# A change to a kernel

A Trainium2 kernel in Tile. Each change is traced through the code before it is run; then its result is given, and at the end why.

## The inputs

From the reference program:

~~~python
D_MODEL = 1024
BATCH = 1
SEQ = 512
DEPTH = 2
HEAD_DIM = 64
N_TOK_HEADS = 12
N_KV_HEADS = 3
GQA_GROUP = N_TOK_HEADS // N_KV_HEADS
N_MEM_HEADS = 4
N_MEM = 256
Q_W = N_TOK_HEADS * HEAD_DIM
KV_W = N_KV_HEADS * HEAD_DIM
QM_W = N_MEM_HEADS * HEAD_DIM
IN_W = Q_W + 2 * KV_W + QM_W
MIX_WIDTH = Q_W + QM_W
D_FF = -(-8 * D_MODEL // (3 * 256)) * 256
N_MIXERS = 3
BLOCK = 128
A_RADIUS = 128
C_GROUPS = ((128, 1), (512, 4), (2048, 16))
ROPE_THETA = 500000.0
ROPE_DIMS = HEAD_DIM // 4
AXIAL_THETA = 10000.0
GRID_W = 64
EPS = 1e-6
N_A = (DEPTH + 2) // N_MIXERS
N_B = (DEPTH + 1) // N_MIXERS
ATTN_SCALE = HEAD_DIM ** -0.5
kernel_name = 'hybrid_interleaved_window_axial_dilated_encoder'
_drawn_inputs = setup_inputs
def setup_inputs(seed: int = 0) -> dict:
    key = jax.random.key(seed)
    ks = jax.random.split(key, 14)
    nrm = jax.random.normal
    f32 = jnp.float32
    return {
        'x': nrm(ks[0], (BATCH, SEQ, D_MODEL), f32),
        'mem': nrm(ks[1], (BATCH, N_MEM, D_MODEL), f32),
        'mem_norm_g': 1.0 + 0.02 * nrm(ks[2], (D_MODEL,), f32),
        'w_in': nrm(ks[3], (DEPTH, D_MODEL, IN_W), f32) * D_MODEL ** -0.5,
        'w_mem_kv': nrm(ks[4], (DEPTH, D_MODEL, 2 * QM_W), f32) * D_MODEL ** -0.5,
        'w_o': nrm(ks[5], (DEPTH, MIX_WIDTH, D_MODEL), f32) * MIX_WIDTH ** -0.5,
        'g_mix_pre': 1.0 + 0.02 * nrm(ks[6], (DEPTH, D_MODEL), f32),
        'g_mix_post': 1.0 + 0.02 * nrm(ks[7], (DEPTH, D_MODEL), f32),
        'attn_sink': 0.5 * nrm(ks[8], (N_A, N_TOK_HEADS), f32),
        'qk_norm_g': 1.0 + 0.02 * nrm(ks[9], (N_B, 2, HEAD_DIM), f32),
        'w_gate_up': nrm(ks[10], (DEPTH, D_MODEL, 2 * D_FF), f32) * D_MODEL ** -0.5,
        'w_down': nrm(ks[11], (DEPTH, D_FF, D_MODEL), f32) * D_FF ** -0.5,
        'g_ffn_pre': 1.0 + 0.02 * nrm(ks[12], (DEPTH, D_MODEL), f32),
        'g_ffn_post': 1.0 + 0.02 * nrm(ks[13], (DEPTH, D_MODEL), f32),
    }
def setup_inputs(seed=0):
    import zlib
    import numpy as np
    out = dict(_drawn_inputs(seed))
    spreads = {}
    factors = {'mem_norm_g': 4.064,
     'attn_sink': 64.0,
     'qk_norm_g': 8.0,
     'g_ffn_pre': 2.764,
     'g_ffn_post': 3.769}
    for name, (base, spread) in spreads.items():
        noise = np.random.default_rng([zlib.crc32(name.encode()), seed]).standard_normal(out[name].shape)
        drawn = base * np.exp(spread * noise) if base else spread * noise
        out[name] = __import__('jax').numpy.asarray(drawn.astype(out[name].dtype))
    for name, factor in factors.items():
        out[name] = (out[name] * factor).astype(out[name].dtype)
    return out
~~~

## The kernel

This version passes the check below.

~~~python
from contextlib import ExitStack
import numpy as np
import concourse.bass as bass
from concourse import mybir
F32 = mybir.dt.float32
F32R = mybir.dt.float32r
AF = mybir.ActivationFunctionType
OP = mybir.AluOpType
AX = mybir.AxisListType
P = 128
S = 512
NT = S // P
D = 1024
KD = D // P
DEPTH = 2
NH = 12
NG = 3
NMH = 4
HD = 64
NMEM = 256
DFF = 2816
NF = DFF // P
EPS = 1e-6
NPART = 2
BIG = 1e37
PACE = [dict(lag=1.75, vlag=0.514, jstep=0.2, kstep=0.5, klag=0.9, qoff=0.0, qlag=0.55, late=2.1),
        dict(lag=1.75, vlag=0.52, jstep=0.21, kstep=0.322, klag=1.386, qoff=0.0, qlag=0.868, late=1.541)]
def _unit_layout(w, k0, nk, c0, nc_):
    v = w[k0 * P:(k0 + nk) * P, c0:c0 + nc_].reshape(nk, P, nc_)
    return v.transpose(1, 0, 2).reshape(P, nk * nc_)
def _pack(w_in, w_mem_kv, w_o, w_gate_up, w_down):
    wkv = np.empty((DEPTH, 4, P, 768), np.float32)
    wq = np.empty((DEPTH, 4, 2, P, 1024), np.float32)
    wm = np.empty((DEPTH, 4, P, 1024), np.float32)
    wo = np.empty((DEPTH, 2, KD // 2, P, 1024), np.float32)
    wgu = np.empty((DEPTH, NF, 2, P, 1024), np.float32)
    wd = np.empty((DEPTH, 2, NF // 2, P, 1024), np.float32)
    for l in range(DEPTH):
        for u in range(4):
            wkv[l, u] = _unit_layout(w_in[l], 2 * u, 2, 768, 384)
            wm[l, u] = _unit_layout(w_mem_kv[l], 2 * u, 2, 0, 512)
        for c in range(4):
            c0 = 256 * c if c < 3 else 1152
            for u in range(2):
                wq[l, c, u] = _unit_layout(w_in[l], 4 * u, 4, c0, 256)
        for h in range(2):
            for u in range(KD // 2):
                wo[l, h, u] = _unit_layout(w_o[l], 2 * u, 2, 512 * h, 512)
            for u in range(NF // 2):
                wd[l, h, u] = _unit_layout(w_down[l], 2 * u, 2, 512 * h, 512)
        for f in range(NF):
            for b in range(2):
                wgu[l, f, b] = _unit_layout(w_gate_up[l], 0, KD, b * DFF + f * P, P)
    return dict(wkv=wkv, wq=wq, wm=wm, wo=wo, wgu=wgu, wd=wd)
def _tables():
    ident = np.eye(P, dtype=np.float32)
    r = np.arange(P)[:, None]
    c = np.arange(P)[None, :]
    mask = np.zeros((P, 3 * P), np.float32)
    mask[:, :P] = np.where(c >= r, 0.0, BIG)
    mask[:, 2 * P:] = np.where(c <= r, 0.0, BIG)
    def tab(pos, n, theta):
        e = (np.arange(0, n, 2, dtype=np.float32) / np.float32(n)).astype(np.float64)
        inv = (np.float64(theta) ** -e).astype(np.float32)
        ang = (pos.astype(np.float32)[:, None] * inv[None, :]).astype(np.float64)
        return np.cos(ang).astype(np.float32), np.sin(ang).astype(np.float32)
    pos = np.arange(S)
    ca, sa = tab(pos, 16, 500000.0)
    cr, sr = tab(pos // 64, 32, 10000.0)
    cc, sc = tab(pos % 64, 32, 10000.0)
    ta = np.stack([np.concatenate([ca, ca], 1), np.concatenate([-sa, sa], 1)])
    tb = np.stack([np.concatenate([cr, cr, cc, cc], 1), np.concatenate([-sr, sr, -sc, sc], 1)])
    ta = ta.reshape(2, NT, P, 16).transpose(2, 0, 1, 3).reshape(P, -1)
    tb = tb.reshape(2, NT, P, 64).transpose(2, 0, 1, 3).reshape(P, -1)
    return dict(ident=ident, mask=mask, ropea=np.ascontiguousarray(ta), ropeb=np.ascontiguousarray(tb))
def _rows(ap, n):
    return bass.AP(tensor=ap.tensor, offset=ap.offset, ap=[[0, P], [1, n]])
class Trunk:
    def __init__(self, tc, a):
        self.tc, self.nc, self.a = tc, tc.nc, a
    def pool(self, stack, name, side="left", **kw):
        return stack.enter_context(self.tc.tile_pool(name=name, bufs=1, side=side, reuse_waits="tile", **kw))
    def psum(self, stack, name):
        return stack.enter_context(self.tc.tile_pool(name=name, bufs=1, space=bass.MemoryType.PSUM,
                                                      reuse_waits="tile"))
    def unit(self, src, dst=None, put=None, x=0, pool=None):
        nc, n = self.nc, src.shape[-1]
        def load():
            raw = self.wraw.tile([P, 1024], F32, tag="raw", name="raw", bufs=3)
            hi, lo = [(pool or self.whl).tile([P, 1024], F32R, tag=z, name=f"w{z}", bufs=4) for z in ("hi", "lo")]
            nc.sync.dma_start(raw[:, :n], src)
            return raw, hi, lo
        def part(t, c0, c1):
            raw, hi, lo = t
            self.split(hi[:, c0:c1], lo[:, c0:c1], raw[:, c0:c1])
        if put is None:
            t = load()
            part(t, 0, n)
            return t[1:]
        box = []
        def first():
            box.append(load())
            dst.append(box[0][1:])
            part(box[0], 0, n // NPART)
        put(x, first)
        for z in range(1, NPART):
            put(x + z / 4, lambda z=z: part(box[0], z * n // NPART, (z + 1) * n // NPART))
    def mm3(self, out, lh, ll, rh, rl, first, last):
        mm = self.nc.tensor.matmul
        mm(out, lh, rh, start=first, stop=False)
        mm(out, lh, rl, start=False, stop=False)
        mm(out, ll, rh, start=False, stop=last)
    def split(self, hi, lo, src):
        self.nc.scalar.activation(hi, src, AF.Copy)
        self.nc.vector.tensor_sub(lo, src, hi.bitcast(F32))
    def split_scaled(self, hi, lo, src, r):
        self.nc.scalar.activation(hi, src, AF.Copy, scale=r)
        self.nc.vector.scalar_tensor_tensor(lo, src, r, hi.bitcast(F32), op0=OP.mult, op1=OP.subtract)
    def rstd(self, r, ss, n):
        g = self.nc.gpsimd
        g.tensor_scalar(r, ss, 1.0 / n, EPS, op0=OP.mult, op1=OP.add)
        g.tensor_tensor(r, r, self.mhalf[:, :r.shape[1]], op=OP.pow)
    def squares(self, x, ss, scratch):
        self.nc.scalar.activation(scratch, x, AF.Square, accum_out=ss)
    def norm_pool(self, stack):
        self.npool = self.pool(stack, "norm", side="right")
    def gain(self, src, tag):
        g = self.npool.tile([P, D], F32, tag=tag, name="gain", bufs=1)
        self.nc.sync.dma_start(g, _rows(src, D))
        return g
    def pre_norm(self, xt, g, his, los, t, scratch, nq=4, rs=None):
        nc = self.nc
        h = self.hbuf.tile([P, D], F32, tag="h", name="h", bufs=1)
        ss = self.small.tile([P, 1], F32, tag="ss", name="ss", bufs=4)
        r = rs[:, t:t + 1] if rs is not None else self.small.tile([P, 1], F32, tag="r", name="r", bufs=4)
        self.squares(xt, ss, scratch)
        self.rstd(r, ss, D)
        if rs is not None:
            nc.vector.tensor_mul(h, xt, g)
        else:
            nc.vector.scalar_tensor_tensor(h, xt, r, g, op0=OP.mult, op1=OP.mult)
        def turn():
            for b in range(2):
                tp = self.tps.tile([P, 4, P], F32, tag="t", name="tp", bufs=2)
                for k in range(4):
                    nc.tensor.transpose(tp[:, k], h[:, (4 * b + k) * P:(4 * b + k + 1) * P], self.ident)
                k0 = 4 * b
                sl = (slice(None), slice(k0 % nq, k0 % nq + 4), slice(t * P, (t + 1) * P))
                self.split(his[k0 // nq][sl], los[k0 // nq][sl], tp)
        return turn
    def scale_rows(self, rs):
        self.rs = rs
        self.rq = self.small.tile([P, NT], F32, tag="rq", name="rq", bufs=2)
        self.nc.gpsimd.tensor_scalar(self.rq, rs, -(HD ** -0.5), 1.0, op0=OP.mult, op1=OP.mult)
    def new_rs(self):
        return self.small.tile([P, NT], F32, tag="rs", name="rs", bufs=3)
    def new_hT(self):
        self.hT = [[self.hp.tile([P, 4, S], F32R, tag=f"h{q}{z}", name="hT", bufs=1) for q in range(2)]
                   for z in range(2)]
        return self.hT
    def hslice(self, z, k, c0, c1):
        return self.hT[z][k // 4][:, k % 4, c0:c1]
    def mk_tiles(self, pool):
        return dict(a=pool.tile([P, NMH, NMEM], F32R, name="kma", tag="kma"),
                    b=pool.tile([P, NMH, NMEM], F32R, name="kmb", tag="kmb"),
                    v=pool.tile([P, 2, NMH, P], F32R, name="vm", tag="vm"))
    def mem_kv(self, l, mk, mT, rs, stage):
        w = []
        def prod(m, st):
            if not w:
                w.extend(self.unit(self.a["wm"][l, u]) for u in range(4))
            ps = self.aps.tile([P, 512], F32, tag="acc", name="ps", bufs=2)
            for k in range(KD):
                ms = (slice(None), k, slice(m * P, (m + 1) * P))
                c = slice((k % 2) * 512, (k % 2) * 512 + 512)
                self.mm3(ps, mT[0][ms], mT[1][ms], w[k // 2][0][:, c], w[k // 2][1][:, c], k == 0, k == KD - 1)
            kv = ps.rearrange("p (z h d) -> p z h d", z=2, d=HD)
            st["k2"] = stage.tile([P, 4, P], F32R, tag="q2", name="k2", bufs=2)
            r = rs[:, m:m + 1]
            self.split_scaled(st["k2"][:, :, :HD], st["k2"][:, :, HD:], kv[:, 0], r)
            self.split_scaled(mk["v"][:, m, :, :HD], mk["v"][:, m, :, HD:], kv[:, 1], r)
        out = []
        for m in range(2):
            st = {}
            out += [lambda m=m, st=st: prod(m, st),
                    lambda m=m, st=st: self.keys(st["k2"], mk["a"], mk["b"], m, 4)]
        return out
    def keys(self, k2, ka, kb, t, n):
        nc = self.nc
        tp = self.tps.tile([P, 4, P], F32, tag="t", name="tp", bufs=2)
        for h in range(n):
            nc.tensor.transpose(tp[:, h], k2[:, h].bitcast(F32), self.ident)
        c = slice(t * P, (t + 1) * P)
        nc.scalar.activation(ka[:, :, c], tp[:, :n], AF.Copy)
        nc.vector.tensor_copy(kb[:HD, :, c], tp[HD:, :n])
        nc.vector.tensor_copy(kb[HD:, :, c], tp[:HD, :n])
    def rope_a(self, x, t, n):
        v = self.nc.vector
        tmp = self.core.tile([P, 4, 16], F32, tag="rt", name="rt", bufs=2)
        cs, sn = self.ropet[:, 0, t], self.ropet[:, 1, t]
        v.tensor_mul(tmp[:, :n, 0:8], x[:, :n, 8:16], sn[:, None, 0:8].to_broadcast([P, n, 8]))
        v.tensor_mul(tmp[:, :n, 8:16], x[:, :n, 0:8], sn[:, None, 8:16].to_broadcast([P, n, 8]))
        v.tensor_mul(x[:, :n, 0:16], x[:, :n, 0:16], cs[:, None, :].to_broadcast([P, n, 16]))
        v.tensor_add(x[:, :n, 0:16], x[:, :n, 0:16], tmp[:, :n])
    def rope_b(self, x, t, n, z):
        nc = self.nc
        v = nc.vector
        tmp = self.core.tile([P, 4, HD], F32, tag="rt", name="rt", bufs=2)
        ss = self.small.tile([P, 4], F32, tag="ss4", name="ss4", bufs=2)
        nc.scalar.activation(tmp[:, :n], x[:, :n], AF.Square)
        v.tensor_reduce(ss[:, :n], tmp[:, :n], axis=AX.X, op=OP.add)
        r = self.small.tile([P, 4], F32, tag="r4", name="r4", bufs=2)
        self.rstd(r[:, :n], ss[:, :n], HD)
        v.tensor_mul(x[:, :n], x[:, :n], r[:, :n, None].to_broadcast([P, n, HD]))
        gc, gs = self.gt[:, z, 0, t], self.gt[:, z, 1, t]
        for b in range(2):
            for h in range(2):
                o = slice(32 * b + 16 * h, 32 * b + 16 * h + 16)
                i = slice(32 * b + 16 * (1 - h), 32 * b + 16 * (1 - h) + 16)
                v.tensor_mul(tmp[:, :n, o], x[:, :n, i], gs[:, None, o].to_broadcast([P, n, 16]))
        v.tensor_mul(x[:, :n], x[:, :n], gc[:, None, :].to_broadcast([P, n, HD]))
        v.tensor_add(x[:, :n], x[:, :n], tmp[:, :n])
    def rope(self, l, x, t, n, z):
        if l == 0:
            self.rope_a(x, t, n)
        else:
            self.rope_b(x, t, n, z)
    def kv_pieces(self, l):
        nc = self.nc
        self.ka = self.core.tile([P, NG, S], F32R, name="ka", tag="ka")
        self.kb = self.core.tile([P, NG, S], F32R, name="kb", tag="kb")
        self.vs = self.core.tile([P, NT, NG, P], F32R, name="vs", tag="vs")
        w = [self.unit(self.a["wkv"][l, u]) for u in range(4)]
        def prod(t, st, u):
            if u == 0:
                st["ps"] = self.aps.tile([P, 512], F32, tag="acc", name="ps", bufs=2)
            ps = st["ps"]
            for k in (2 * u, 2 * u + 1):
                c = slice((k % 2) * 384, (k % 2) * 384 + 384)
                self.mm3(ps[:, :384], self.hslice(0, k, t * P, t * P + P), self.hslice(1, k, t * P, t * P + P),
                         w[u][0][:, c], w[u][1][:, c], k == 0, k == KD - 1)
            if u == 3:
                kv = ps[:, :384].rearrange("p (z h d) -> p z h d", z=2, d=HD)
                r = self.rs[:, t:t + 1]
                self.split_scaled(self.vs[:, t, :, :HD], self.vs[:, t, :, HD:], kv[:, 1], r)
                kx = self.core.tile([P, 4, HD], F32, tag="qx", name="kx", bufs=3)
                nc.scalar.activation(kx[:, :NG], kv[:, 0], AF.Copy, scale=r)
                self.rope(l, kx, t, NG, 1)
                st["k2"] = self.core.tile([P, 4, P], F32R, tag="q2", name="k2", bufs=3)
                self.split(st["k2"][:, :NG, :HD], st["k2"][:, :NG, HD:], kx[:, :NG])
        out = []
        for t in range(NT):
            st = {}
            out.append(([lambda t=t, st=st, u=u: prod(t, st, u) for u in range(4)],
                        lambda t=t, st=st: self.keys(st["k2"], self.ka, self.kb, t, NG)))
        return out
    def q_pieces(self, l, c, qTs, put, x0):
        nc = self.nc
        w = []
        for z in range(2):
            self.unit(self.a["wq"][l, c, z], w, put, x0 - 1.5 + z / 2)
        def prod(t, st, u):
            if c not in qTs:
                qTs[c] = self.core.tile([P, 4, S], F32R, tag="qT", name="qT", bufs=2)
            if u == 0:
                st["ps"] = self.aps.tile([P, 512], F32, tag="acc", name="ps", bufs=2)
            ps = st["ps"]
            for k in (2 * u, 2 * u + 1):
                cs = slice((k % 4) * 256, (k % 4) * 256 + 256)
                self.mm3(ps[:, :256], self.hslice(0, k, t * P, t * P + P), self.hslice(1, k, t * P, t * P + P),
                         w[k // 4][0][:, cs], w[k // 4][1][:, cs], k == 0, k == KD - 1)
            if u == 3:
                qx = self.core.tile([P, 4, HD], F32, tag="qx", name="qx", bufs=3)
                q = ps[:, :256].rearrange("p (h d) -> p h d", d=HD)
                if l == 1 and c < 3:
                    nc.scalar.activation(qx, q, AF.Copy, scale=self.rs[:, t:t + 1])
                else:
                    nc.scalar.activation(qx, q, AF.Copy, scale=self.rq[:, t:t + 1])
                if c < 3:
                    self.rope(l, qx, t, 4, 0)
                st["q2"] = self.core.tile([P, 4, P], F32R, tag="q2", name="q2", bufs=3)
                self.split(st["q2"][:, :, :HD], st["q2"][:, :, HD:], qx)
        def stage(t, st):
            tp = self.tps.tile([P, 4, P], F32, tag="t", name="tp", bufs=2)
            for h in range(4):
                nc.tensor.transpose(tp[:, h], st["q2"][:, h].bitcast(F32), self.ident)
            nc.scalar.activation(qTs[c][:, :, t * P:(t + 1) * P], tp, AF.Copy)
        out = []
        for t in range(NT):
            st = {}
            out.append(([lambda t=t, st=st, u=u: prod(t, st, u) for u in range(4)],
                        lambda t=t, st=st: stage(t, st)))
        return out
    def score(self, hd, i):
        nc = self.nc
        nk, sink = hd["nk"], hd["sink"]
        if i == 0:
            hd["rng"] = [(max(0, z - 1), min(NT, z + 2)) if sink is not None else (0, nk) for z in range(NT)]
            hd["nm"] = self.small.tile([P, 4], F32, tag="nm", name="nm", bufs=4)
            hd["den"] = self.small.tile([P, 4], F32, tag="den", name="den", bufs=4)
            hd["p"] = []
        nm, den = hd["nm"], hd["den"]
        k0, k1 = hd["rng"][i]
        n = (k1 - k0) * P
        s = self.aps.tile([P, 512], F32, tag="s", name="s", bufs=3)
        qi = hd["q"]()[:, i * P:(i + 1) * P]
        nc.tensor.matmul(s[:, :n], qi, hd["ka"][:, k0 * P:k1 * P], start=True, stop=False)
        nc.tensor.matmul(s[:, :n], qi, hd["kb"][:, k0 * P:k1 * P], start=False, stop=True)
        w = 3 * P if sink is not None else nk * P
        p = self.core.tile([P, w], F32, tag=f"p{nk}", name="p", bufs=self.pbufs[nk])
        src = s
        if sink is not None:
            off = (k0 - i + 1) * P
            nc.vector.tensor_tensor_reduce(p[:, :n], s[:, :n], self.mask[:, off:off + n], scale=1.0,
                                           scalar=self.nsink[:, sink:sink + 1], op0=OP.add, op1=OP.min,
                                           accum_out=nm[:, i:i + 1])
            src = p
        else:
            nc.vector.tensor_reduce(nm[:, i:i + 1], s[:, :n], axis=AX.X, op=OP.min)
        nc.scalar.activation(p[:, :n], src[:, :n], AF.Exp, bias=nm[:, i:i + 1], scale=-1.0,
                             accum_out=den[:, i:i + 1])
        hd["p"].append(p)
        if i < NT - 1:
            return
        rd = self.small.tile([P, 4], F32, tag="rd", name="rd", bufs=4)
        if sink is not None:
            es = self.small.tile([P, 4], F32, tag="es", name="es", bufs=3)
            nc.scalar.activation(es, nm, AF.Exp, bias=self.sink[:, sink:sink + 1], scale=1.0)
            nc.vector.tensor_add(den, den, es)
        nc.vector.reciprocal(rd, den)
        for z, (k0, k1) in enumerate(hd["rng"]):
            n = (k1 - k0) * P
            self.pooled = nc.gpsimd.tensor_scalar(hd["p"][z][:, :n], hd["p"][z][:, :n], rd[:, z:z + 1], 1.0,
                                                  op0=OP.mult, op1=OP.mult)
    def turn(self, hd, j):
        nc = self.nc
        qs = [i for i in range(NT) if hd["rng"][i][0] <= j < hd["rng"][i][1]]
        m = len(qs)
        tp = self.tps.tile([P, 4, P], F32, tag="t", name="tp", bufs=2)
        for z, i in enumerate(qs):
            jj = j - hd["rng"][i][0]
            nc.tensor.transpose(tp[:, z], hd["p"][i][:, jj * P:(jj + 1) * P], self.ident)
        th = self.core.tile([P, 4, P], F32R, tag="th", name="th", bufs=4)
        tl = self.core.tile([P, 4, P], F32R, tag="tl", name="tl", bufs=4)
        self.split(th[:, :m], tl[:, :m], tp[:, :m])
        hd[j] = (qs[0] * P, (qs[-1] + 1) * P, th[:, :m].rearrange("p a b -> p (a b)"),
                 tl[:, :m].rearrange("p a b -> p (a b)"))
    def value(self, hd, j):
        nc = self.nc
        if j == 0:
            hd["o"] = self.aps.tile([P, S], F32, tag="pv", name="o", bufs=1)
        o, hg = hd["o"], hd["hg"]
        c0, c1, th, tl = hd[j]
        last = j == hd["nk"] - 1
        nc.tensor.matmul(o[:, c0:c1], hd["v"][j], th, start=(j == 0), stop=False, skip_group_check=True)
        nc.tensor.matmul(o[:, c0:c1], hd["v"][j], tl, start=False, stop=last, skip_group_check=True)
        if not last:
            return
        odd = hg % 2
        here = slice(HD, P) if odd else slice(0, HD)
        there = slice(0, HD) if odd else slice(HD, P)
        tmp = self.core.tile([P, S], F32, tag="tmp", name="tmp", bufs=2)
        nc.scalar.activation(tmp[here], o[there], AF.Copy)
        nc.vector.tensor_add(self.tok[here, hg // 2], o[here], tmp[here])
    def consts(self, glob, tmp):
        nc, a = self.nc, self.a
        self.ropet = glob.tile([P, 2, NT, 16], F32, name="ropet")
        nc.gpsimd.dma_start(self.ropet.rearrange("p a t d -> p (a t d)"), a["ropea"])
        self.sink = glob.tile([P, NH], F32, name="sink")
        self.nsink = glob.tile([P, NH], F32, name="nsink")
        nc.gpsimd.dma_start(self.sink, _rows(a["attn_sink"], NH))
        nc.gpsimd.tensor_scalar(self.nsink, self.sink, -1.0, 1.0, op0=OP.mult, op1=OP.mult)
        rt = tmp.tile([P, 2, NT, HD], F32, name="ropeb")
        nc.gpsimd.dma_start(rt.rearrange("p a t d -> p (a t d)"), a["ropeb"])
        g = tmp.tile([P, 2, HD], F32, name="qkg")
        nc.gpsimd.dma_start(g.rearrange("p z d -> p (z d)"), _rows(a["qk_norm_g"], 2 * HD))
        nc.gpsimd.tensor_scalar(g[:, 0], g[:, 0], -(HD ** -0.5), 1.0, op0=OP.mult, op1=OP.mult)
        self.gt = glob.tile([P, 2, 2, NT, HD], F32, name="gt")
        for z in range(2):
            nc.gpsimd.tensor_mul(self.gt[:, z, 0], rt[:, 0], g[:, z, None, :].to_broadcast([P, NT, HD]))
            for b in range(2):
                for h in range(2):
                    o = slice(32 * b + 16 * h, 32 * b + 16 * h + 16)
                    i = slice(32 * b + 16 * (1 - h), 32 * b + 16 * (1 - h) + 16)
                    nc.gpsimd.tensor_mul(self.gt[:, z, 1, :, o], rt[:, 1, :, o],
                                         g[:, z, None, i].to_broadcast([P, NT, 16]))
    def mixer(self, l, mk, late):
        nc = self.nc
        pc = PACE[l]
        if l == 0:
            self.mask = self.core.tile([P, 3 * P], F32, name="mask", tag="mask")
            nc.gpsimd.dma_start(self.mask, self.a["mask"])
        self.pbufs = {4: 12 if l == 0 else 10, 2: 6}
        qT, items = {}, []
        def put(x, f):
            items.append((x, len(items), f))
        def lay(tiles, x0, dx, lag):
            for t, (prods, last) in enumerate(tiles):
                for u, f in enumerate(prods):
                    put(x0 + (t + u / len(prods)) * dx, f)
                put(x0 + (t + 1) * dx + lag, last)
        def heads():
            for hg in range(NH + NMH):
                c, h = divmod(hg, 4)
                hd = dict(hg=hg, q=lambda c=c, h=h: qT[c][:, h], sink=hg if l == 0 and c < 3 else None)
                if c < 3:
                    hd.update(nk=NT, ka=self.ka[:, c], kb=self.kb[:, c], v=[self.vs[:, j, c] for j in range(NT)])
                else:
                    hd.update(nk=2, ka=mk["a"][:, h], kb=mk["b"][:, h], v=[mk["v"][:, j, h] for j in range(2)])
                for i in range(NT):
                    put(hg + i / 4, lambda hd=hd, i=i: self.score(hd, i))
                for j in range(hd["nk"]):
                    x = hg + pc["lag"] + j * (pc["jstep"] if c < 3 else 2 * pc["jstep"])
                    put(x, lambda hd=hd, j=j: self.turn(hd, j))
                    put(x + pc["vlag"], lambda hd=hd, j=j: self.value(hd, j))
        if True:
            def reload():
                with self.tc.issue_after(self.pooled.ins):
                    for z in "abv":
                        nc.gpsimd.dma_start(mk[z], self.spill[z])
            for z, f in enumerate(late):
                put(-8 * pc["kstep"] - 1 + (pc["late"] + z) * pc["kstep"], f)
            lay(self.kv_pieces(l), -8 * pc["kstep"] - 1, pc["kstep"], pc["klag"])
            lay(self.q_pieces(l, 0, qT, put, -4 * pc["kstep"] - 1), -4 * pc["kstep"] - 1, pc["kstep"], pc["klag"])
            for c in range(1, 4):
                x0 = 4 * c - 5 + pc["qoff"]
                lay(self.q_pieces(l, c, qT, put, x0), x0, 1, pc["qlag"])
            if l:
                put(1, reload)
            heads()
            for _, _, f in sorted(items, key=lambda z: z[:2]):
                f()
    def post_norm(self, t, o, y, ss, g, gn, resid, dst, rs):
        nc = self.nc
        xt = self.npool.tile([P, D], F32, tag="x", name="xt", bufs=2)
        nc.sync.dma_start(xt, resid[t])
        r = self.small.tile([P, 1], F32, tag="ro", name="ro", bufs=4)
        nc.gpsimd.tensor_tensor(r, ss[:, 0:1], ss[:, 1:2], op=OP.add)
        self.rstd(r, r, D)
        for h in range(2):
            c = slice(512 * h, 512 * h + 512)
            nc.vector.scalar_tensor_tensor(y[:, c], o[h], r, g[:, c], op0=OP.mult, op1=OP.mult)
        nc.vector.tensor_add(y, y, xt)
        nc.sync.dma_start(dst[t], y)
        if gn is not None:
            return self.pre_norm(y, gn, self.hT[0], self.hT[1], t, xt, rs=rs)
    def new_y(self):
        return self.npool.tile([P, D], F32, tag="y", name="y", bufs=2)
    def prod(self, ps, get, nk, k, t, wu):
        c = slice((k % 2) * 512, (k % 2) * 512 + 512)
        self.mm3(ps, get(0, k, t), get(1, k, t), wu[0][:, c], wu[1][:, c], k == 0, k == nk - 1)
    def mix_out(self, get, w, wpool, gpost, gpre, resid, dst):
        g, gn = self.gain(gpost, "gpost"), self.gain(gpre, "gpre")
        wu = [[self.unit(w[h, u], pool=wpool if h else None) for u in range(4)] for h in range(2)]
        self.new_hT()
        late = []
        for t in range(NT):
            ps = [self.mps.tile([P, 512], F32, tag="mm", name="ps", bufs=6) for _ in range(2)]
            ss = self.small.tile([P, 2], F32, tag="ss2", name="ss2", bufs=4)
            y = self.new_y()
            for h in range(2):
                for k in range(KD):
                    self.prod(ps[h], get, KD, k, t, wu[h][k // 2])
                self.squares(ps[h], ss[:, h:h + 1], y[:, 512 * h:512 * h + 512])
            late.append(self.post_norm(t, ps, y, ss, g, gn, resid, dst, None))
            if t:
                late.pop(0)()
        return late
    def ffn_out(self, get, w, gpost, gpre, resid, dst, rs):
        nc = self.nc
        g = self.gain(gpost, "gpost")
        gn = self.gain(gpre, "gpre") if gpre is not None else None
        o0 = [self.npool.tile([P, 512], F32, tag=f"o{t}", name="o0", bufs=1) for t in range(NT)]
        ss = self.small.tile([P, NT, 2], F32, tag="sso", name="sso", bufs=2)
        nu = NF // 2
        for h in range(2):
            ps = [self.mps.tile([P, 512], F32, tag="mm", name="ps", bufs=6) for _ in range(NT)]
            tail = nu - 4 if h else nu
            for u in range(tail):
                wu = self.unit(w[h, u])
                for t in range(NT):
                    for k in (2 * u, 2 * u + 1):
                        self.prod(ps[t], get, NF, k, t, wu)
            if h == 0:
                for t in range(NT):
                    nc.vector.tensor_copy(o0[t], ps[t])
                    self.squares(ps[t], ss[:, t, 0:1], self.new_y()[:, :512])
        wu = [self.unit(w[1, u]) for u in range(tail, nu)]
        if gn is not None:
            self.new_hT()
        late = []
        for t in range(NT):
            for k in range(2 * tail, NF):
                self.prod(ps[t], get, NF, k, t, wu[k // 2 - tail])
            y = self.new_y()
            self.squares(ps[t], ss[:, t, 1:2], y[:, 512:])
            late.append(self.post_norm(t, [o0[t], ps[t]], y, ss[:, t], g, gn, resid, dst, rs))
            if gn is not None and t:
                late.pop(0)()
        if rs is not None:
            self.scale_rows(rs)
        return late
    def ffn(self, l, fpool, late):
        nc = self.nc
        F = [[fpool.tile([P, 2, S], F32R, tag=f"f{q}{z}", name="f", bufs=1) for q in range(NF // 2)]
             for z in range(2)]
        w = {}
        def gate_up(f, c0, c1, pg):
            for b in range(2):
                for k in range(KD):
                    s = slice(k * P, (k + 1) * P)
                    self.mm3(pg[b][:, c0:c1], w[f][b][0][:, s], w[f][b][1][:, s], self.hslice(0, k, c0, c1),
                             self.hslice(1, k, c0, c1), k == 0, k == KD - 1)
        def act(f, c0, c1, pg):
            sl = self.npool.tile([P, D], F32, tag="y", name="sl", bufs=2)
            nc.scalar.activation(sl[:, c0:c1], pg[0][:, c0:c1], AF.Silu)
            nc.vector.tensor_mul(sl[:, c0:c1], sl[:, c0:c1], pg[1][:, c0:c1])
            self.split(F[0][f // 2][:, f % 2, c0:c1], F[1][f // 2][:, f % 2, c0:c1], sl[:, c0:c1])
        def banks():
            return [self.mps.tile([P, 512], F32, tag="mm", name="pg", bufs=6) for _ in range(2)]
        def units(f):
            w[f] = [self.unit(self.a["wgu"][l, f, b]) for b in range(2)]
        pgs = []
        for f in range(2):
            units(f)
            pgs.append(banks())
            gate_up(f, 0, 256, pgs[f])
        for z in late:
            z()
        for f in range(2):
            gate_up(f, 256, 512, pgs[f])
            act(f, 0, 512, pgs[f])
        for f in range(2, NF):
            units(f)
            pg = banks()
            gate_up(f, 0, 512, pg)
            act(f, 0, 512, pg)
        return lambda z, k, t: F[z][k // 2][:, k % 2, t * P:(t + 1) * P]
    def start(self, mk, tokp):
        nc, a = self.nc, self.a
        with ExitStack() as st:
            tmp = self.pool(st, "memtmp")
            mT = [tmp.tile([P, KD, NMEM], F32R, name=f"mT{z}") for z in range(2)]
            mk1 = self.mk_tiles(tmp)
            gm = self.gain(a["mem_norm_g"], "gpost")
            g0 = self.gain(a["g_mix_pre"][0], "gpre")
            rm, rs = self.new_rs(), self.new_rs()
            for m in range(2):
                xt = self.npool.tile([P, D], F32, tag="x", name="xt", bufs=2)
                nc.sync.dma_start(xt, a["mem"][0, m * P:(m + 1) * P])
                self.pre_norm(xt, gm, [mT[0]], [mT[1]], m, tmp.tile([P, D], F32, tag="scr", name="scr", bufs=2), nq=KD, rs=rm)()
            self.new_hT()
            steps = self.mem_kv(0, mk, mT, rm, tmp) + self.mem_kv(1, mk1, mT, rm, tmp)
            xs = []
            for t in range(NT):
                steps[2 * t]()
                xt = self.npool.tile([P, D], F32, tag="y", name="xt", bufs=2)
                nc.sync.dma_start(xt, a["x"][0, t * P:(t + 1) * P])
                xs.append(self.pre_norm(xt, g0, self.hT[0], self.hT[1], t, tmp.tile([P, D], F32, tag="scr", name="scr", bufs=2), rs=rs))
                if t:
                    steps[2 * t - 1]()
                    xs.pop(0)()
            self.scale_rows(rs)
            steps[-1]()
            self.consts(self.glob, tmp)
            for z in "abv":
                nc.gpsimd.dma_start(self.spill[z], mk1[z])
        return xs
    def run(self):
        tc, nc, a = self.tc, self.nc, self.a
        with ExitStack() as top:
            top.enter_context(tc.manual_schedule(engines={mybir.EngineType.PE}))
            glob = self.glob = self.pool(top, "glob")
            self.small = self.pool(top, "small")
            self.wraw = self.pool(top, "wraw")
            self.whl = self.pool(top, "whl")
            self.hp = self.pool(top, "hT")
            self.hbuf = self.pool(top, "h")
            self.tps = self.psum(top, "tps")
            dram = top.enter_context(tc.tile_pool(name="dram", bufs=1, space=bass.MemoryType.DRAM))
            xs = [[dram.tile([P, D], F32, name=f"x{i}{t}", tag=f"x{i}{t}") for t in range(NT)] for i in range(3)]
            self.spill = dict(a=dram.tile([P, NMH, NMEM], F32R, name="ska", tag="ska"),
                              b=dram.tile([P, NMH, NMEM], F32R, name="skb", tag="skb"),
                              v=dram.tile([P, 2, NMH, P], F32R, name="svm", tag="svm"))
            x0 = [a["x"][0, t * P:(t + 1) * P] for t in range(NT)]
            out = [a["out"][0, t * P:(t + 1) * P] for t in range(NT)]
            self.ident = glob.tile([P, P], F32, name="ident")
            nc.sync.dma_start(self.ident, a["ident"])
            self.mhalf = glob.tile([P, 4], F32, name="mhalf")
            nc.gpsimd.memset(self.mhalf, -0.5)
            norm = ExitStack()
            self.norm_pool(norm)
            late = []
            for l in range(DEPTH):
                mix = ExitStack()
                tokp = self.pool(mix, f"tok{l}")
                core = ExitStack()
                self.aps = self.psum(core, f"aps{l}")
                mkp = self.pool(core, f"mk{l}")
                mk = self.mk_tiles(mkp)
                if l == 0:
                    late = self.start(mk, tokp)
                norm.close()
                self.core = self.pool(core, f"core{l}")
                self.tok = tokp.tile([P, KD, S], F32, name="tok")
                self.mixer(l, mk, late)
                core.close()
                norm = ExitStack()
                self.norm_pool(norm)
                post = ExitStack()
                self.mps = self.psum(post, f"mps{l}")
                thp = self.pool(mix, f"tokhl{l}")
                tok = [[thp.tile([P, S], F32R, name=f"tok{k}{z}") for k in range(KD)] for z in range(2)]
                for k in range(KD):
                    self.split(tok[0][k], tok[1][k], self.tok[:, k])
                wop = self.pool(mix, f"wo{l}")
                late = self.mix_out(lambda z, k, t: tok[z][k][:, t * P:(t + 1) * P], a["wo"][l], wop,
                                    a["g_mix_post"][l], a["g_ffn_pre"][l], x0 if l == 0 else xs[1], xs[2 * l])
                mix.close()
                ff = ExitStack()
                fpool = self.pool(ff, f"f{l}")
                get = self.ffn(l, fpool, late)
                last = l == DEPTH - 1
                late = self.ffn_out(get, a["wd"][l], a["g_ffn_post"][l], None if last else a["g_mix_pre"][l + 1],
                                    xs[2 * l], out if last else xs[1], None if last else self.new_rs())
                ff.close()
                post.close()
            norm.close()
def kernel(x, mem, mem_norm_g, w_in, w_mem_kv, w_o, g_mix_pre, g_mix_post, attn_sink,
           qk_norm_g, w_gate_up, w_down, g_ffn_pre, g_ffn_post):
    import concourse.bacc as _bacc
    import concourse.tile as _tile
    from concourse.bass_utils import run_bass_kernel_spmd as _run
    arr = lambda v: np.ascontiguousarray(np.asarray(v))
    ins = dict(x=x, mem=mem, mem_norm_g=mem_norm_g, g_mix_pre=g_mix_pre, g_mix_post=g_mix_post,
               attn_sink=attn_sink, qk_norm_g=qk_norm_g, g_ffn_pre=g_ffn_pre, g_ffn_post=g_ffn_post)
    ins = {k: arr(v) for k, v in ins.items()}
    ins.update(_pack(*[arr(v) for v in (w_in, w_mem_kv, w_o, w_gate_up, w_down)]))
    ins.update(_tables())
    nc = _bacc.Bacc("TRN2", target_bir_lowering=False, num_devices=1)
    arrays, aps = {}, {}
    for name, v in ins.items():
        arrays[f"in_{name}_dram"] = v
        aps[name] = nc.dram_tensor(f"in_{name}_dram", v.shape, mybir.dt.from_np(v.dtype), kind="ExternalInput").ap()
    aps["out"] = nc.dram_tensor("out_0_dram", (1, S, D), F32, kind="ExternalOutput").ap()
    with _tile.TileContext(nc) as tc:
        Trunk(tc, aps).run()
    r = _run(nc, [arrays], core_ids=[0])
    return r.results[0]["out_0_dram"]
~~~

## The check

Each version is built for the chip and then run in the instruction-level simulator with its race detector on. The run must end, and the outputs must be finite and agree with the reference within bounds. A version can fail by a data race, a semaphore race, a deadlock, NaN or inf, wrong values, a read of memory that it has not written, or a refusal by the build. The simulator fills memory that was never written with NaN and refuses most reads of bytes that still belong to an earlier tile. Tile gives a tile its slot at its first write; tiles of one tag take their slots in the order in which the code first writes them, while other ready work may be reordered; a deadlock over slots is found when the kernel is built.

## Change 1, to the kernel above

~~~diff
--- before.py
+++ after.py
@@ -302,7 +302,7 @@
         nm, den = hd["nm"], hd["den"]
         k0, k1 = hd["rng"][i]
         n = (k1 - k0) * P
-        s = self.aps.tile([P, 512], F32, tag="s", name="s", bufs=3)
+        s = self.aps.tile([P, 512], F32, tag="s", name="s", bufs=2)
         qi = hd["q"]()[:, i * P:(i + 1) * P]
         nc.tensor.matmul(s[:, :n], qi, hd["ka"][:, k0 * P:k1 * P], start=True, stop=False)
         nc.tensor.matmul(s[:, :n], qi, hd["kb"][:, k0 * P:k1 * P], start=False, stop=True)
@@ -348,7 +348,7 @@
     def value(self, hd, j):
         nc = self.nc
         if j == 0:
-            hd["o"] = self.aps.tile([P, S], F32, tag="pv", name="o", bufs=1)
+            hd["o"] = self.aps.tile([P, S], F32, tag="pv", name="o", bufs=2)
         o, hg = hd["o"], hd["hg"]
         c0, c1, th, tl = hd[j]
         last = j == hd["nk"] - 1
~~~

### Trace

1. Hunk 1, in `score`: the PSUM tag `"s"` of pool `aps{l}` drops from `bufs=3` to `bufs=2`; shape `[P, 512]` F32 is one bank per slot. Hunk 2, in `value`: tag `"pv"` of the same pool rises from `bufs=1` to `bufs=2`; shape `[P, S]`, one bank per slot. No index, operand or instruction changes.

2. Bank count during the mixer. `tps` has tag `"t"` with `bufs=2`, and `[P, 4, P]` F32 is 2 KiB, so 2 banks. `aps` has `"acc"` 2, `"s"` 2, `"pv"` 2, which is 6. The total is 8 of 8; before it was 2+2+3+1 = 8. `mps` opens after `core.close()`, so it does not add: 2+6 = 8 then. The space holds.

3. Do two slots for `s` make a deadlock? TensorE order is fixed by `manual_schedule(engines={PE})`, so the code order after sorting matters. Each `score(hd, i)` writes `s` with two matmuls, and its readers are `tensor_tensor_reduce` alone (sink, where the Exp is on `p`), or `tensor_reduce` then Exp on `src = s`. A release of `s` needs only those readers. The reduce needs a `p` slot and `nm`; Exp needs `p` and `den`.

4. What do the `p` slots wait on? Tag `p4` has 12 (layer 0) or 10 (layer 1) slots. A slot is freed by the transposes in `turn`, and those are on PE. For head hg, `score` i is at hg + i/4; `turn` j at hg + 1.75 + 0.2j, so j = 0..3 lies at 1.75, 1.95, 2.15, 2.35 (layer 1: up to 2.38). For layer 1, all four p tiles of a head live until turn 3 at hg+2.38. Scores written by then run through hg+2.25, which are 4+4+2 = 10 tiles.

5. Does the PE order then block on `p`? In layer 1 the score of head hg+2, i=2 at hg+2.5 is the 11th tile and reuses head hg's p0, whose last transpose is at hg+2.38, earlier. With `s` at 2 slots, score n on PE waits for the readers of score n-2. Those readers need the p slot of n-2 only, already released by earlier PE work than score n-2's own. Since p demand is met at every score in PE order, no reader waits on later PE work. For layer 0 the 12 slots are slacker: p0 of a head is read by turns 0 and 1.

6. The tag `p2` has 6 slots, only head group c=3. Step 2·jstep: turns at 1.75 and 2.15 (layer 0), 1.75 and 2.17 (layer 1). Scores at i = 0..3 per head give tiles at hg+0 .. hg+2, i.e. up to 9 before turn 1. Does the 7th tile, at hg+1.5, reuse p0 of head hg, released at hg+2.15? It does, so the reader of that score waits on a later PE transpose. This needs care with fewer `s` slots.

7. Trace with head 12 at x=12. Tiles 1–4 at 12..12.75, 5,6 at 13, 13.25, tile 7 at 13.5 (head 13, i=2), tile 8 at 13.75; turn(12,0) at 13.75 sorts by insertion index after or before. `heads` inserts head 12's turns before head 13's scores, so turn(12,0) precedes tile 8. Tile 9 at 14, tile 10 at 14.25, and turn(12,1) at 14.15 (layer 0) or 14.17 (layer 1).

8. PE order is therefore: tile 7, turn0, tile 8, tile 9, turn1, tile 10. Tile 7's reader Exp writes p in slot of tile 1, which is freed after turn1's transpose of p0. For `nk=2`, `sink` is None, so `tensor_reduce` reads `s` and Exp reads `s`: tile 7's `s` is held until turn1.

9. Slots of `s`: tiles 7 and 8 take the two slots. Tile 9 needs tile 7's `s`, held until its Exp, which waits on turn1, which PE meets after tile 9. That is a cycle: tile 9 matmul → Exp of tile 7 → slot p0 → turn(12,1) transpose → after tile 9 on PE. With 3 slots, tiles 7, 8, 9 fit, turn1 runs, then tile 10 proceeds.

10. Is the p width or the order able to break the cycle? `rng` for `nk=2` is `(0, 2)` at every z, so turn j=1 does read every p tile, `qs` being all four. `pbufs` is `{4: ..., 2: 6}` in both layers, and `nk = 2` gives tag `p2`. `value(12,0)` at 14.264 plays no part. The PE order is manual, so tile 9 cannot be put behind turn1. The cycle stands.

11. The second `pv` slot: `o` is filled at j=0 and read by the two additions; an extra slot only loosens. It has no effect on step 9's cycle, since `pv` is not `s`.

12. Weighing: banks fit, and no new unordered access appears because Tile adds the waits. The slot cycle at head 14's first score in the layer 0 mixer is certain on every schedule, as PE order is fixed. The forecast is a deadlock over slots, found when the kernel is built.

Verdict before the run: it deadlocks (chance of passing: 4 in 100).

### Result

The version deadlocked.

~~~text
DeadlockException: Deadlock detected!
Tile raw_2661 (needed by I-2664, InstDMACopy from kernel.py::91) is waiting for a slot of tag 'raw' (without tag= or offset=, a tile's tag is its name) of pool 'wraw' (bufs=3); all of that tag's slots are held by raw_2643, raw_2649, raw_2655.
Tile p_2378 (needed by I-2380, InstActivation from kernel.py::320) is waiting for a slot of tag 'p2' of pool 'core0' (bufs=6); all of that tag's slots are held by p_2272, p_2286, p_2304, p_2319, p_2346, p_2360.
Tile s_2411 (needed by I-2412, InstMatmult from kernel.py::307) is waiting for a slot of tag 's' (without tag= or offset=, a tile's tag is its name) of pool 'aps0' (bufs=2); all of that tag's slots are held by s_2375, s_2392.
If the tiles on a line above must be live at the same time, raise bufs= for their tag or give some of them another tag.
  line 646, in kernel: with _tile.TileContext(nc) as tc:
~~~

## Trying a fix

Step 9 found this cycle: s_2411 is its tile 9, s_2375 and s_2392 are tiles 7 and 8, and p_2378 is tile 7's probability tile, waiting on six `p2` slots. The repair must put head 12's second turn before tile 9.

~~~diff
--- before.py
+++ after.py
@@ -411,5 +411,5 @@
                     put(hg + i / 4, lambda hd=hd, i=i: self.score(hd, i))
                 for j in range(hd["nk"]):
-                    x = hg + pc["lag"] + j * (pc["jstep"] if c < 3 else 2 * pc["jstep"])
+                    x = hg + pc["lag"] + j * pc["jstep"]
                     put(x, lambda hd=hd, j=j: self.turn(hd, j))
                     put(x + pc["vlag"], lambda hd=hd, j=j: self.value(hd, j))
~~~

Head 12's second turn moves to 13.95, or 13.96 in layer 1, ahead of tile 9 at 14. Tiles 7 and 8 then wait only on earlier TensorE work, and later memory heads repeat this. No slot or bank is added, and `th`, `tl` and `pv` stay within their counts. Products and their order within a head stay. Remaining risk: another tag blocking at the new order, which looks small because values also move earlier with their turns. Chance of passing: 90 in 100.

The patched version passed the check.

The run confirms that the new order is free of the deadlock; it was not run on a chip. The patch cures the fault and keeps both slot counts, giving up only the wider spacing of the memory heads' turns. The try's "The repair must put head 12's second turn before tile 9" is too strong: by the same count a seventh `p2` slot in `self.pbufs` would also serve, if its space fits. The try's "Tiles 7 and 8 then wait only on earlier TensorE work" is false as written: their Exps still wait on the turn at 13.95 (13.96 in layer 1), which stands after both scores. What matters is that it now stands before tile 9.

## Why change 1 failed

Where one engine's order is fixed, a score tile's first matmul may wait, of that engine's work, only for what stands earlier in that order. The order comes from `manual_schedule(engines={mybir.EngineType.PE})` and the sort key in `mixer`. Before the change, a third score slot let TensorE issue one more score and so reach the turn that frees the `p2` slots.

On a chip. The build stops while the instructions are being ordered, so no program exists and nothing reaches a chip.

The trace in hindsight. Step 9 decided it, building on steps 6 to 8, and the run of the patched version agrees: moving the second turn of each memory head earlier, with its value, was enough, with both slot counts of the change kept.

These numbers hold on a recount: 8 banks, turns at 13.75 and 14.15, tile 9 at 14, tile 10 at 14.25, `value(12,0)` at 14.264. Some details are false. Step 11 says that `o` is filled at j=0 and read by "the two additions", but its matmuls run for every j, and `value` reads it with one `nc.scalar.activation` Copy of `o[there]` and one `tensor_add` of `o[here]`. Step 3's "The reduce needs a `p` slot" holds only for heads with a sink: elsewhere `tensor_reduce` writes `nm` alone and the Exp is the first to need `p`, as the message's `InstActivation` shows. The conclusions do not rest on these details.

Step 3 reads a fixed TensorE order from `manual_schedule`, whose body is not printed; both results agree with it. The trace did not foresee the `raw` line, which is likely a consequence, as the patched version leaves the tag `raw` alone and passes. Step 5's count for tag `p4` agrees with that pass too, since its slots and turns were not changed.

To carry over. When a change cuts the PSUM slots of a score tile on an engine with fixed order, count the scores issued from the first one whose reader lacks an output slot, that one included, up to the transpose that frees that slot. The score slots must cover them all; otherwise the transpose must stand earlier or the output tag needs more slots. Do this for each tag, here `p2` with six slots apart from `p4`.
